# A change to a kernel

A Trainium2 kernel in Tile. Each change is traced through the code before it is run; then its result is given, and at the end why.

## The inputs

From the reference program:

~~~python
D_MODEL = 1024
BATCH = 1
SEQ = 256
DEPTH = 2
N_EVEN = (DEPTH + 1) // 2
N_ODD = DEPTH // 2
A_QK_DIM = 64
A_V_DIM = 2 * A_QK_DIM
A_WIDTH = D_MODEL // 2
A_HEADS = A_WIDTH // A_V_DIM
ROPE_DIM = A_QK_DIM // 4
ROPE_THETA = 500000.0
Q_BLOCK = 128
B_WIDTH = D_MODEL // 2
B_HEADS = 8
B_HEAD_DIM = B_WIDTH // B_HEADS
CONV_WIDTH = 4
LRU_C = 8.0
IN_WIDTH = 3 * A_WIDTH + 2 * B_WIDTH
POOL_WINDOWS = (2, 4, 8, 16)
POOL_GROUPS = len(POOL_WINDOWS)
POOL_GROUP_DIM = D_MODEL // POOL_GROUPS
FFN_DIM = 2816
N_EXPERTS = 8
TOP_K = 2
EXPERT_DIM = 3584
NORM_EPS = 1e-6
SUBLN_EPS = 1e-5
kernel_name = "hybrid_diffattn_rglru_pool_moe"
~~~

The reference program's inputs, by name, type and shape:

~~~text
x: float32 [1, 256, 1024]
ln_mix_even: float32 [1, 1024]
w_in_even: float32 [1, 1024, 2560]
lam_q1: float32 [1, 64]
lam_k1: float32 [1, 64]
lam_q2: float32 [1, 64]
lam_k2: float32 [1, 64]
subln_g: float32 [1, 128]
conv_w: float32 [1, 4, 512]
conv_b: float32 [1, 512]
rg_wa: float32 [1, 8, 64, 64]
rg_ba: float32 [1, 8, 64]
rg_wx: float32 [1, 8, 64, 64]
rg_bx: float32 [1, 8, 64]
rg_lam: float32 [1, 512]
w_out_even: float32 [1, 1024, 1024]
ln_ffn_even: float32 [1, 1024]
ffn_wg: float32 [1, 1024, 2816]
ffn_wu: float32 [1, 1024, 2816]
ffn_wd: float32 [1, 2816, 1024]
ln_mix_odd: float32 [1, 1024]
pool_w: float32 [1, 4, 256, 256]
pool_scale: float32 [1, 1024]
ln_ffn_odd: float32 [1, 1024]
router_w: float32 [1, 1024, 8]
moe_wg: float32 [1, 8, 1024, 3584]
moe_wu: float32 [1, 8, 1024, 3584]
moe_wd: float32 [1, 8, 3584, 1024]
final_g: float32 [1024]
~~~

## The kernel

This version passes the check below. Parts that the changes do not touch are left out, as marked.

~~~python
import math
from contextlib import ExitStack
import numpy as np
import concourse.bass as bass
import concourse.tile as tile
from concourse import mybir
from concourse._compat import with_exitstack
F32 = mybir.dt.float32
F32R = mybir.dt.float32r
BF16 = mybir.dt.bfloat16
I32 = mybir.dt.int32
U32 = mybir.dt.uint32
AF = mybir.ActivationFunctionType
OP = mybir.AluOpType
AX = mybir.AxisListType
P = 128
S = 256
D = 1024
KD = D // P
NT = S // P
W = 2048
H = 4
FFN = 2816
FC = FFN // 256
E = 8
ED = 3584
# ... lines 27 to 33 stand in the diff
HALLEY = math.sqrt(3 / 8)
LAM_INIT = 0.8 - 0.6 * math.exp(-0.3 * 0)
C_MASK, C_TRI, C_ONE, C_IOTA, C_ROPE, C_BAND = 0, 128, 256, 384, 512, 576
NB = 3 * 4 * P
C_END = C_BAND + NB
# ... lines 39 to 46 stand in the diff
    act, dve, pool, pe, sp = nc.scalar, nc.vector, nc.gpsimd, nc.tensor, nc.sync
    ctx.enter_context(tc.manual_schedule())
    keep = ctx.enter_context(tc.tile_pool(name="keep", bufs=1))
    raws = ctx.enter_context(tc.tile_pool(name="raws", bufs=RA))
    halves = ctx.enter_context(tc.tile_pool(name="halves", bufs=HB))
    ps = ctx.enter_context(tc.tile_pool(name="ps", bufs=1, space=bass.MemoryType.PSUM))
    def bank(tag, name):
        return ps.tile([P, 512], F32, tag=tag, name=name, bufs={"acc": 4, "gu": 3, "tp": 1}[tag])
    h = keep.tile([P, NT, D], F32, name="h")
    cs = keep.tile([P, C_BAND], F32, name="cs")
    pr = keep.tile([P, Q_END], F32, name="pr")
    act.dma_start(pr, prm)
    sp.dma_start(h[:, :, 0:512], x.rearrange("(t p) d -> p t d", p=P)[:, :, 0:512])
    ident = pr[:, Q_ID:Q_ID + P]
    junk = keep.tile([P, D // 2], BF16, name="junk")
    warm = keep.tile([P, 2], F32, name="warm")
    pool.memset(warm, 0.0)
    dve.memset(junk, 0.0)
    act.activation(warm, warm, AF.Copy)
    def keep_warm(n, src):
        b = bank("gu", "warm")
        for _ in range(n):
            pe.matmul(b[:, 0:src.shape[-1]], src[:, 0:P], src, start=True, stop=True)
    keep_warm(WARM[2], junk)
# ... lines 71 to 78 left out
    for n in range(E * EC + 1):
        if n < E * EC:
# ... lines 81 to 83 left out
    raw, split, at = {}, {}, {"load": 0, "piece": 0}
    slots = [raws] * RA
    class Again:
        def __init__(self, t):
            self.t = t
        def tile(self, *a, **k):
            return self.t
    def more_slots(new):
        slots[:0] = new
    def load_to(n):
        while at["load"] < min(n, len(order)):
# ... lines 95 to 100 left out
            for a in range(cut):
                if i == 0 and a:
                    sp.dma_start(h[:, :, 512:1024], x.rearrange("(t p) d -> p t d", p=P)[:, :, 512:1024])
                s_ = slice(a * W // cut, (a + 1) * W // cut)
# ... lines 105 to 109 left out
    def split_half(i, a, eng=None):
        if i >= len(order) or (i, a) in split:
            return
        s_ = slice(a * W // 2, (a + 1) * W // 2)
        r = raw[i][:, s_]
        hi, lo = split[i, a] = [halves.tile([P, W // 2], F32R, tag=tag, name=f"{tag}{i}{a}") for tag in ("hi", "lo")]
        act.activation(hi, r, AF.Copy)
        (eng or (pool if on_pool(i, a) else dve)).tensor_tensor(lo, r, hi.bitcast(F32), op=OP.subtract)
# ... lines 118 to 120 left out
    def run_quarters(parts, splits, jobs, eng):
        for q, mms in enumerate(parts):
# ... lines 123 to 126 left out
            for job in jobs.get(q + 0.5, ()):
# ... lines 128 to 131 left out
    def run_piece(products, jobs=None, when=(0, 2), eng=None):
        i = at["piece"]
        at["piece"] += 1
        width, mms = products
        mms = mms(blocks(i, width))
        n = len(mms) // 4
        load_to(i + 1 + len(slots))
        run_quarters([mms[q * n:(q + 1) * n] for q in range(4)], {q: [(i + 2, a)] for a, q in enumerate(when)}, jobs or {}, eng)
    def run_two(products, jobs):
        i = at["piece"]
        at["piece"] += 2
        m = [mms(blocks(i + j, width)) for j, (width, mms) in enumerate(products)]
        n = len(m[0]) // 2
        load_to(i + 1 + len(slots))
        run_quarters([m[j][a * n:(a + 1) * n] for a in range(2) for j in range(2)],
                     {2 * j + a: [(i + 2 + j, a)] for j in range(2) for a in range(2)}, jobs, None)
    def halve(dh, dl, src, scale=None):
        if scale is None:
            act.activation(dh, src, AF.Copy)
            dve.tensor_sub(dl, src, dh.bitcast(F32))
        else:
            act.activation(dh, src, AF.Copy, scale=scale)
            dve.scalar_tensor_tensor(dl, src, scale, dh.bitcast(F32), op0=OP.mult, op1=OP.subtract)
    nwt = keep.tile([P, 2, 8], F32, name="nwt")
    def rstd_steps(dst, v_):
        t_ = nwt[:, 1, 0:v_.shape[-1]]
        return [lambda: dve.tensor_scalar(dst.bitcast(I32), v_.bitcast(I32), -0.5, float(0x5F1FFFF9), op0=OP.mult, op1=OP.add),
                lambda: dve.scalar_tensor_tensor(t_, dst, -0.703952253, dst, op0=OP.mult, op1=OP.mult),
                lambda: dve.tensor_mul(t_, t_, v_),
                lambda: dve.scalar_tensor_tensor(dst, t_, 0.703952253 * 2.38924456, dst, op0=OP.add, op1=OP.mult),
                lambda: dve.scalar_tensor_tensor(t_, dst, HALLEY, dst, op0=OP.mult, op1=OP.mult),
                lambda: dve.tensor_mul(t_, t_, v_),
                lambda: dve.scalar_tensor_tensor(t_, t_, -1.25 / HALLEY, t_, op0=OP.add, op1=OP.mult),
                lambda: dve.scalar_tensor_tensor(dst, t_, 1.875, dst, op0=OP.add, op1=OP.mult)]
# ... lines 166 to 174 stand in the diff
    def finish_rs():
        for step in rs_steps():
            step()
    def new_xt(name):
        return [keep.tile([P, KD, S], F32R, tag="x" + p, name=name + p, bufs=2) for p in "hl"]
    def transpose_pair(kk):
        b = bank("gu", f"xt{kk}").rearrange("p (k s) -> p k s", k=2)
        for k2 in range(2):
            for t in range(NT):
                k = 2 * kk + k2
                pe.transpose(b[:, k2, t * P:(t + 1) * P], h[:, t, k * P:(k + 1) * P], ident)
        return b
    def halve_pair(kk, b, dst, gain, between=None):
        ks = [(2 * kk + k2, b[:, k2, :]) for k2 in range(2)]
        for k, src in ks:
            act.activation(dst[0][:, k, :], src, AF.Copy, scale=gain[:, k:k + 1])
        for k, src in ks:
            dve.scalar_tensor_tensor(dst[1][:, k, :], src, gain[:, k:k + 1], dst[0][:, k, :].bitcast(F32),
                                     op0=OP.mult, op1=OP.subtract)
# ... lines 194 to 197 left out
    rsr = keep.tile([P, S], F32, name="rsr")
    def rs_row_a(p):
        rows_["dg"] = p.tile([P, NT, P], F32, tag="dg", name="dg", bufs=1)
        for t in range(NT):
            dve.tensor_scalar(rows_["dg"][:, t, :], ident, rs[:, t:t + 1], None, op0=OP.mult)
    def rs_row_b():
        b = bank("tp", "rsr")
        for t in range(NT):
            pe.matmul(b[:, t * P:(t + 1) * P], cs[:, C_ONE:C_ONE + P], rows_["dg"][:, t, :], start=True, stop=True)
        act.activation(rsr, b[:, 0:S], AF.Copy)
    load_to(2)
    rows_ = {}
    with tc.tile_pool(name="mix", bufs=1) as mx:
# ... lines 211 to 222 left out
        for kk in range(2):
# ... lines 224 to 238 left out
        st = mx.tile([P, 8, 4], F32, name="st")
# ... lines 240 to 297 left out
        def conv(ch):
            act.activation(cv[:, ch, :], xb[:, ch, 4:], AF.Identity, bias=pr[:, Q_CB + ch:Q_CB + ch + 1],
                           scale=pr[:, Q_CW + 12 + ch:Q_CW + 13 + ch])
# ... lines 301 to 338 left out
        def rope(t, a):
            r0 = C_ROPE + t * 32
# ... lines 341 to 380 left out
        def scores_c(g):
            t, h0, hs = GROUPS[g]
            nk = (t + 1) * P
            for i in range(hs):
                e = es[t, h0 + i] = mx.tile([P, 2, S], F32, name="ex", bufs=4)
                for m in range(2):
                    c = 4 * m + h0 + i
                    act.activation(e[:, m, 0:nk], sb[g][m][:, i * nk:(i + 1) * nk], AF.Exp, bias=nmx[:, t, c:c + 1],
                                   scale=0.125, accum_out=sums[:, t, c:c + 1])
# ... lines 390 to 421 left out
        def values_b(t):
            for hd in range(H):
                act.activation(junk[:, 0:P], ob[t][:, hd * P:(hd + 1) * P], AF.Square,
                               accum_out=nrm[:, 0, 4 * t + hd:4 * t + hd + 1])
# ... lines 426 to 450 left out
        F = lambda f, *a: (lambda: f(*a))
# ... lines 452 to 455 left out
        bq = [bank("acc", f"q{t}") for t in range(NT)]
        run_piece(tokens(bq, 0), {0: [F(xb_out, 0, x0[0][:, 0:S]), F(xb_out, 1, x0[1][:, 0:S])],
                                  1: [F(conv, 0), F(xb_out, 2, x1[:, 0, :]), F(xb_out, 3, x1[:, 1, :])],
                                  2: [F(conv, 1)], 2.5: [prepare_more, prepare_b], 3: [F(conv, 2)]})
        run_piece(tokens(bq, 1), {0: [F(conv, 3)], 2: [F(gates_a, 0, 0)], 2.5: [prepare_c], 3: [F(gates_b, 0, 0)]})
        bk = [bank("acc", f"k{t}") for t in range(NT)]
        run_piece(tokens(bk, 0), {0: [F(qk_out, bq, 0, 0), F(rope, 0, 0), F(qk_out, bq, 0, 1), F(rope, 1, 0),
# ... lines 463 to 465 left out
        run_piece(tokens(bk, 1), {1: [F(qkT_a, 0, 0)], 2: [F(qkT_a, 0, 1), F(qkT_b, 0, 0)], 3: [F(qkT_b, 0, 1), lru_b]})
        g0, g1 = ch_bank("g0"), ch_bank("g1")
        run_piece(channels(g0), {0: [F(qk_out, bk, 1, 0), F(rope, 0, 1), F(qk_out, bk, 1, 1), F(rope, 1, 1)], 1: [lru_c],
                                 3: [lru_d, F(qkT_a, 1, 0)]})
        run_piece(channels(g1), {0: [F(qkT_a, 1, 1), F(qkT_b, 1, 0), F(qkT_b, 1, 1), F(gb_a, g0[:, 0, :], 0), F(gb_a, g0[:, 1, :], 1)],
                                 1: [F(gb_b, 0)],
                                 2: [F(scores_a, 0), F(gb_b, 1)], 3: [F(scores_b, 0)]})
        bv = [bank("acc", f"v{t}") for t in range(NT)]
        run_piece(tokens(bv, 0), {0: [F(gb_a, g1[:, 0, :], 2), F(gb_a, g1[:, 1, :], 3)], 0.5: [F(scores_a, 1), F(scores_c, 0)],
                                  1: [F(scores_b, 1)], 2.5: [F(scores_c, 1), F(scores_d, 0)], 3: [F(scores_a, 2)]})
        run_piece(tokens(bv, 1), {0: [F(weights_a, 0), F(scores_b, 2)],
                                  0.5: [F(scores_c, 2), F(scores_d, 1), F(weights_b, 0, dve.tensor_copy)],
                                  1: [F(gb_b, 2)], 2.5: [F(scores_d, 2), F(gb_b, 3)]})
        late_jobs[0] = {0: [F(weights_a, 1), F(v_out, bv, 0), F(v_out, bv, 1)], 1: [F(weights_b, 1, act.copy), F(weights_a, 2)],
                        2: [F(values_a, 0), F(weights_b, 2, act.copy)], 3: [F(values_b, 0), F(values_a, 1)]}
        late_jobs[1] = {0: [F(values_b, 1), values_c], 2: [F(values_d, 0), F(values_d, 1)],
                        3: [F(outT_a, 0), F(outT_a, 1), F(outT_b, 0), F(outT_b, 1)]}
        acc, het = {}, {}
        def out_products(pc):
            if pc == 0:
                for n in range(2):
                    for t in range(NT):
                        acc[t, n] = bank("acc", f"wo{t}{n}")
            k0 = (4, 6, 0, 2)[pc]
            return 512, lambda w: [(acc[t, n], mt[t_][:, k0 + k, t * P:(t + 1) * P], w(2 * n + k)[u],
                                    pc == 0 and k == 0 and i == 0, pc == 3 and k == 1 and i == 2)
                                   for n in range(2) for t in range(NT) for k in range(2) for i, (u, t_) in enumerate(PARTS)]
        for pc in range(2):
# ... lines 494 to 502 stand in the diff
        dve.tensor_add(hv, hv, acc[t, n])
    def norm_pair(kk, gain, dst, between=()):
        halve_pair(kk, transpose_pair(kk), dst, gain, between)
    run_piece(out_products(2))
# ... lines 507 to 514 stand in the diff
    cnt = late.tile([P, E], F32, name="cnt")
    most = late.tile([P, 1], I32, name="most")
# ... lines 517 to 543 stand in the diff
        i8 = iota[:, 0:E]
        for t in range(NT):
            dve.tensor_tensor(lower[:, t], i8.rearrange("p (a b) -> p a b", a=1).to_broadcast([P, E, E]),
                              i8.rearrange("p (a b) -> p a b", b=1).to_broadcast([P, E, E]), op=OP.is_lt)
    def scale_pool(a):
        v_ = raw[MOE0 - 1][:, a * W // 2:(a + 1) * W // 2].rearrange("p (g k c) -> p g k c", g=2, k=2)
        for k in range(2):
            pool.tensor_tensor(v_[:, :, k, :], v_[:, :, k, :], rows_["ps"][:, a], op=OP.mult)
    def gate_up(bs, first):
        if first:
            return P, lambda w: [(bs[g], w(2 * k + g)[u], xt[t_][:, k, :], k == 0 and i == 0, k == KD - 1 and i == 2)
                                 for k4 in range(2) for g in range(2) for i, (u, t_) in enumerate(PARTS)
                                 for k in range(4 * k4, 4 * k4 + 4)]
        return P, lambda w: [(bs[g], w(KD * g + k)[u], xt[t_][:, k, :], k == 0 and i == 0, k == KD - 1 and i == 2)
                             for g in range(2) for i, (u, t_) in enumerate(PARTS) for k in range(KD)]
    def down(c):
        ht = het.pop(c)
        if c == 0:
            for n in range(2):
                for t in range(NT):
                    acc[t, n] = bank("acc", f"dn{t}{n}")
        return 512, lambda w: [(acc[t, n], ht[t_][:, k, t * P:(t + 1) * P], w(2 * n + k)[u], c == 0 and k == 0 and i == 0,
                                c == FC - 1 and k == 1 and i == 2)
                               for n in range(2) for t in range(NT) for k in range(2) for i, (u, t_) in enumerate(PARTS)]
    def hidden(j, bs, eng=pool):
        c, k = divmod(j, 2)
        if k == 0:
            het[c] = [work.tile([P, 2, S], F32R, name=n, bufs=2) for n in ("heth", "hetl")]
        th_, tl_ = het[c]
        gu = work.tile([P, 2, S], F32, name="gu_", bufs=1)
        sg = work.tile([P, S], F32, name="sg", bufs=1)
        he = work.tile([P, S], F32, name="he", bufs=1)
        for g in range(2):
            dve.tensor_tensor(gu[:, g, :], bs[g], rsr, op=OP.mult)
        act.activation(sg, gu[:, 0, :], AF.Silu)
        eng.tensor_tensor(he, sg, gu[:, 1, :], op=OP.mult)
        act.activation(th_[:, k, :], he, AF.Copy)
        eng.tensor_tensor(tl_[:, k, :], he, th_[:, k, :].bitcast(F32), op=OP.subtract)
# ... lines 582 to 584 left out
    first = [[bank("acc", f"gu{j}{g}")[:, 0:S] for g in range(2)] for j in range(2)]
    run_two([gate_up(bs, True) for bs in first],
            {0: [load_late], 1: [F(norm_pair, 2, lnf, xt), F(norm_pair, 3, lnf, xt)], 1.5: [F(squares, 0)], 2.5: [F(squares, 1)],
             3.5: [finish_rs, F(rs_row_a, work)]})
    for j in range(2, 2 * FC):
        b = bank("gu", f"gu{j}")
        bs = [b[:, g * S:(g + 1) * S] for g in range(2)]
        if j == 2:
            jobs = {2: [rs_row_b], 3.5: [F(hidden, 0, first[0], dve)]}
        elif j == 3:
            jobs = {0.5: [F(hidden, 1, first[1], dve)], 2.5: [F(hidden, 2, prev)]}
        else:
            jobs = {0.5: [F(hidden, j - 1, prev)]}
        if j == 5:
            jobs[1] = [bands]
        if j == 2 * FC - 1:
            jobs[2] = [F(scale_pool, 0), F(scale_pool, 1)]
        run_piece(gate_up(bs, False), jobs)
        prev = bs
        if j == 2 * FC - 1:
            more_slots([Again(keep.tile([P, W], F32, tag="xl", name="spare", bufs=2))])
        if j % 2:
            run_piece(down(j // 2 - 1), {0: [F(hidden, j, bs, dve)]} if j == 2 * FC - 1 else None)
    xp = new_xt("xp")
    lno = pr[:, Q_LNO:Q_LNO + 8]
    steps = rs_steps()
    run_piece(down(FC - 1), {1.5: [F(add_half, 0, 0)], 2: [F(squares, 0, (0,))], 2.5: [F(add_half, 0, 1)],
                             3: [F(squares, 0, (1,)), F(add_half, 1, 0), F(squares, 1, (0,))]}, (0,), pool)
    tb = [transpose_pair(kk) for kk in range(2)]
    add_half(1, 1)
    tb.append(transpose_pair(2))
    halve_pair(0, tb[0], xp, lno)
    squares(1, (1,))
    halve_pair(1, tb[1], xp, lno, steps)
    halve_pair(2, tb[2], xp, lno, steps)
    for step in steps:
# ... lines 621 to 628 stand in the diff
            pz[t, n] = bank("acc", f"pw{t}{n}")
    pool_products = 256, lambda w: [(pz[t, n][:, g2 * 256:(g2 + 1) * 256], xp[t_][:, 4 * n + 2 * g2 + k2, t * P:(t + 1) * P],
                                     w(4 * n + 2 * g2 + k2)[u], k2 == 0 and i == 0, k2 == 1 and i == 2)
                                    for n in range(2) for t in range(NT) for g2 in range(2) for k2 in range(2)
                                    for i, (u, t_) in enumerate(PARTS)]
    def mixed_out(t, n):
        ns = slice(n * 512, (n + 1) * 512)
        halve(hh[:, t, ns], hl[:, t, ns], pz[t, n], rs[:, t:t + 1])
    def band(t, n):
        b = pd[t, n] = bank("acc", f"pd{t}{n}")
        for g2 in range(2):
            g = 2 * n + g2
            gs = slice(g * 256, (g + 1) * 256)
            if t == 0:
                terms = ((bah[:, 0, g, :], hh[:, 0, gs]), (bah[:, 0, g, :], hl[:, 0, gs]), (bal[:, g, :], hh[:, 0, gs]))
            else:
                terms = ((bah[:, 1, g, :], hh[:, 0, gs]), (bah[:, 1, g, :], hl[:, 0, gs]),
                         (bah[:, 2, g, :], hh[:, 1, gs]), (bah[:, 2, g, :], hl[:, 1, gs]))
            for i, (l, r) in enumerate(terms):
                pe.matmul(b[:, g2 * 256:(g2 + 1) * 256], l, r, start=i == 0, stop=i == len(terms) - 1)
    def band_out(t, n):
        hv = h[:, t, n * 512:(n + 1) * 512]
# ... lines 651 to 696 stand in the diff
    dve.tensor_tensor(ahead[:, :, :, 1, :], other, own, op=OP.is_gt)
    dve.tensor_tensor(ahead[:, :, :, 0, :], ahead[:, :, :, 0, :], lower, op=OP.mult)
    dve.tensor_reduce(rank, ahead, axis=AX.XY, op=OP.add)
    dve.tensor_scalar(mskb, rank, 1.5, None, op0=OP.is_lt)
    pp_ = bank("acc", "pos")
    pe.matmul(pp_[:, 0:E], trib[:, 0, :], mskb[:, 0, :], start=True, stop=True)
    pe.matmul(pp_[:, E:2 * E], trib[:, 1, :], mskb[:, 0, :], start=True, stop=False)
    pe.matmul(pp_[:, E:2 * E], trib[:, 0, :], mskb[:, 1, :], start=False, stop=True)
    for t in range(NT):
# ... lines 706 to 713 stand in the diff
        dve.tensor_scalar(sgn, rank, 0.0, 2.0, op0=OP.is_equal, op1=OP.mult)
        dve.tensor_sub(sgn, sgn, mskb)
        dve.tensor_mul(tmp8, sgn, lg)
        dve.tensor_reduce(gt[:, 0], tmp8, axis=AX.X, op=OP.add)
        dve.tensor_mul(gt[:, 0], gt[:, 0], rs)
    def slot_scalars_b():
        act.activation(gt[:, 1], gt[:, 0], AF.Tanh, scale=0.5)
        one8 = cs[:, C_ONE:C_ONE + E]
        for t in range(NT):
            dve.tensor_scalar(sc4[:, t, :, 0], one8, rs[:, t:t + 1], None, op0=OP.mult)
        for t in range(NT):
            dve.scalar_tensor_tensor(sc4[:, t, :, 1], one8, rs[:, t:t + 1], sc4[:, t, :, 0].bitcast(F32), op0=OP.mult, op1=OP.subtract)
        for t in range(NT):
            dve.scalar_tensor_tensor(cmb[:, t, :], sgn[:, t, :], gt[:, 1, t:t + 1], mskb[:, t, :], op0=OP.mult, op1=OP.add)
        for t in range(NT):
            dve.tensor_scalar(tmp8[:, t, :], cmb[:, t, :], rs[:, t:t + 1], 0.5, op0=OP.mult, op1=OP.mult)
        dve.tensor_copy(sc4[:, :, :, 2], tmp8)
        dve.tensor_sub(sc4[:, :, :, 3], tmp8, sc4[:, :, :, 2].bitcast(F32))
    def counted():
# ... lines 733 to 784 stand in the diff
    def down_products(bs, ht, first, last):
        return 512, lambda w: [(bs[j], ht[t_][:, k, :], w(2 * j + k)[u], first and k == 0 and i == 0, last and k == 1 and i == 2)
                               for j in range(2) for k in range(2) for i, (u, t_) in enumerate(PARTS)]
    def expert_down(n):
        e, c = divmod(n, EC)
        if c == 0:
            ycc[e] = [bank("acc", f"y{e}{i}") for i in range(2)]
# ... lines 792 to 799 stand in the diff
        b = bank("tp", f"mt{n}").rearrange("p (k s) -> p k s", k=4)
        for k2 in range(2):
            pe.transpose(b[:, k2, :], het[n][:, k2 * P:(k2 + 1) * P], ident)
        het[n] = b
    def expert_hidden_c(n):
        b = het[n]
        het[n] = [work.tile([P, 2, P], F32R, name=t_, bufs=2) for t_ in ("heth", "hetl")]
        halve(*het[n], b[:, 0:2, :])
# ... lines 808 to 817 stand in the diff
    N = E * EC
    last = len(order) - 1
    for n in range(N):
        e, c = divmod(n, EC)
        jobs = [{}, {}, {}]
        def do(piece, q, f, *a):
            jobs[piece].setdefault(q, []).append(F(f, *a))
        if n == 0:
            for kk in range(2, 4):
                do(0, 0, gather_b, 0, kk)
                do(0, 0, gather_c, 0, kk)
            do(0, 1, finish_rs)
            do(0, 2.5, slot_scalars_a)
            do(1, 0.5, slot_scalars_b)
        if n == 1:
            do(0, 1, slots_b, 0)
            do(0, 1.5, expert_hidden_a, 0, e, prev)
            do(1, 1, expert_hidden_b, 0)
            do(1, 2, expert_hidden_c, 0)
        elif n:
# ... lines 838 to 844 stand in the diff
            do(1, 1, scatter_b, e - 1, 0, 0)
            do(1, 3, scatter_b, e - 1, 0, 1)
            do(2, 1, scatter_a, e - 1, 1, ycc[e - 1][1])
# ... lines 848 to 867 stand in the diff
            do(2, 3, expert_hidden_c, n)
            do(2, 3, split_half, last, 0)
            do(2, 3, split_half, last, 1)
        if n:
            run_piece(expert_down(n - 1), jobs[2])
        prev = b
    e = E - 1
    def norm_out(scattered=lambda j, t: None):
        hg = raws.tile([P, W], F32, tag="raw", name="ho").rearrange("p (t d) -> p t d", t=NT)
        for j in range(2):
# ... lines 878 to 885 stand in the diff
            for t in range(NT):
                if t:
                    act.activation(hg[:, t, js], hg[:, t, js], AF.Copy, scale=rs[:, t:t + 1])
                else:
                    dve.tensor_scalar(hg[:, t, js], hg[:, t, js], rs[:, t:t + 1], None, op0=OP.mult)
                sp.dma_start(out[t * P:(t + 1) * P, js], hg[:, t, js])
    rows_["fg"] = raws.tile([P, W], F32, tag="raw", name="fg")[:, 0:D]
    sp.dma_start(rows_["fg"], row[:, R_FG:R_FG + D].to_broadcast([P, D]))
    run_piece(expert_down(N - 1), {2.5: [F(scatter_a, e, 0, ycc[e][0], halves)]})
    scatter_a(e, 1, ycc[e][1], halves)
    norm_out(lambda j, t: scatter_b(e, j, t))
    def whole(src, width):
        r = raws.tile([P, W], F32, tag="raw", name="over")
        sp.dma_start(r, src)
        n = W // 2 // width
        parts = []
        for a in range(2):
            s_ = slice(a * W // 2, (a + 1) * W // 2)
            hi, lo = (halves.tile([P, W // 2], F32R, tag=tag, name="over" + tag) for tag in ("hi", "lo"))
            act.activation(hi, r[:, s_], AF.Copy)
            dve.tensor_tensor(lo, r[:, s_], hi.bitcast(F32), op=OP.subtract)
            parts.append((hi, lo))
        return lambda b: [x_[:, b % n * width:(b % n + 1) * width] for x_ in parts[b // n]]
    def run(products, src):
        width, mms = products
# ... lines 911 to 940 stand in the diff
                run(expert_gate_up(b, xe[0], a), m_gu[(e * EC + c) * 2 + a])
            expert_hidden_a(0, 0, b)
            expert_hidden_b(0)
            expert_hidden_c(0)
            bs = [bank("acc", f"yo{j}") for j in range(2)]
            run(down_products(bs, het.pop(0), True, True), m_dn[e * EC + c])
            for j in range(2):
                dve.tensor_add(y[:, j], y[:, j], bs[j])
        for j in range(2):
            scatter_a(0, j, y[:, j])
            for t in range(NT):
                scatter_b(0, j, t)
    many = nc.values_load(most[0:1, 0:1], min_val=0, max_val=S)
    with tc.If(many > P):
        with tc.For_i(0, E, 1) as e_:
            rest_of(e_)
        norm_out()
def constants():
    c = np.zeros((P, C_END), np.float32)
    i = np.arange(P)
    c[:, C_MASK:C_MASK + P] = np.where(i[None, :] <= i[:, None], 0.0, NEG)
# ... lines 962 to 964 left out
    inv = np.float32(500000.0) ** (-np.arange(0, 16, 2, dtype=np.float32) / np.float32(16))
    for t in range(NT):
        ang = ((i + t * P).astype(np.float32)[:, None] * inv[None, :]).astype(np.float32)
        co, si = np.cos(ang), np.sin(ang)
        c[:, C_ROPE + 32 * t:C_ROPE + 32 * t + 32] = np.concatenate([co, co, -si, si], 1)
    src, dst = np.arange(S)[:, None], np.arange(S)[None, :]
    bands = [[], [], []]
    for w in WINDOWS:
        inside = (src <= dst) & (src > dst - w)
        a = inside / np.minimum(dst + 1, w) - (src == dst)
        for i, (r, q) in enumerate(((0, 0), (0, P), (P, P))):
            bands[i].append(a[r:r + P, q:q + P])
    c[:, C_BAND:C_END] = np.concatenate(sum(bands, []), 1)
    return c
def cols(a, n):
    return np.asarray(a).reshape(n, P).T
def rows(w, k):
    kt = w.shape[0] // P
    return w.reshape(kt // k, k, P, w.shape[1]).transpose(0, 2, 1, 3).reshape(kt // k, P, -1)
def wide_rows(w):
    return w.reshape(-1, 2, P, 2, 512).transpose(0, 2, 3, 1, 4).reshape(-1, P, W)
def channel_pairs(w):
    return w.reshape(KD, P, -1, 2, P).transpose(2, 1, 3, 0, 4).reshape(-1, P, W)
def by_row(w):
    return w.reshape(-1, P, 2, KD, P).transpose(0, 1, 3, 2, 4).reshape(-1, P, W)
def layout(i):
    g = {k: np.asarray(v) for k, v in i.items()}
    prm = np.concatenate([cols(g["ln_mix_even"], 8), cols(g["ln_ffn_even"], 8), cols(g["ln_mix_odd"], 8),
# ... lines 993 to 999 stand in the diff
        for c in range(4):
            for k in range(2):
                gate[64 * k:64 * k + 64, c, n, 64 * k:64 * k + 64] = w[2 * c + k]
    wi = g["w_in_even"][0]
    q, k, v, xb, gb = (wi[:, 512 * n:512 * n + 512] for n in range(5))
    w_in = np.concatenate([by_row(channel_pairs(xb)[:1]), channel_pairs(xb)[1:]] + [rows(w, 4) for w in (q, k)]
                          + [channel_pairs(gb), rows(v, 4)], 0)
    w_out = wide_rows(g["w_out_even"][0])[[2, 3, 0, 1]]
    def pair(a, b):
        n = a.shape[-1] // 256
        both = np.stack([a.reshape(2, 4, P, n, 256), b.reshape(2, 4, P, n, 256)], 4)
        return both.transpose(3, 0, 2, 1, 4, 5).reshape(2 * n, P, W)
    both = np.stack([g[n][0].reshape(KD, P, 2 * FC, P) for n in ("ffn_wg", "ffn_wu")], 0)
    w_gu = both.transpose(3, 2, 0, 1, 4).reshape(2 * FC, P, W)
    w_gu = np.concatenate([by_row(w_gu[:2]), w_gu[2:]], 0)
    w_dn = wide_rows(g["ffn_wd"][0])
    w_pool = g["pool_w"][0].reshape(4, 2, P, 256).transpose(2, 0, 1, 3).reshape(1, P, W)
    m_gu = np.concatenate([pair(g["moe_wg"][0, e], g["moe_wu"][0, e]) for e in range(E)], 0)
    m_dn = wide_rows(g["moe_wd"][0].reshape(E * ED, D))
    rtr = g["router_w"][0].reshape(KD, P, E).transpose(1, 0, 2)
    r = {"x": g["x"][0], "cst": constants(), "prm": prm, "row": row, "gate": gate, "rtr": rtr, "w_in": w_in,
         "w_out": w_out, "w_gu": w_gu, "w_dn": w_dn, "w_pool": w_pool, "m_gu": m_gu, "m_dn": m_dn}
    return {k: np.ascontiguousarray(v) for k, v in r.items()}
def kernel(**inputs):
# ... lines 1024 to 1027 left out
    for name, a in layout(inputs).items():
        arrays[f"in_{name}"] = a
        args.append(nc.dram_tensor(f"in_{name}", a.shape, mybir.dt.from_np(a.dtype), kind="ExternalInput").ap())
    o = nc.dram_tensor("out_0", (S, D), F32, kind="ExternalOutput").ap()
# ... lines 1032 to 1034 left out
    return np.asarray(r.results[0]["out_0"]).reshape(1, S, D)
~~~

## The check

Each version is built for the chip and then run in the instruction-level simulator with its race detector on. The run must end, and the outputs must be finite and agree with the reference within bounds. A version can fail by a data race, a semaphore race, a deadlock, NaN or inf, wrong values, a read of memory that it has not written, or a refusal by the build. The simulator fills memory that was never written with NaN and refuses most reads of bytes that still belong to an earlier tile. Tile gives a tile its slot at its first write; tiles of one tag take their slots in the order in which the code first writes them, while other ready work may be reordered; a deadlock over slots is found when the kernel is built.

## Change 1, to the kernel above

~~~diff
--- before.py
+++ after.py
@@ -27,7 +27,7 @@
 EC = ED // 256
 WINDOWS = (2, 4, 8, 16)
 NEG = -1.0e30
-RA, RB, RC, HB = 5, 3, 2, 5
+RA, RB, HB = 5, 5, 5
 WARM = (10, 8, 8)
 MOE0 = 10 + 4 + 3 * FC + 1
 PARTS = ((0, 0), (0, 1), (1, 0))
@@ -39,8 +39,8 @@
 Q_LNE, Q_LNF, Q_LNO, Q_LNR, Q_SUB, Q_CW, Q_CB, Q_BA, Q_BX, Q_LAM = 0, 8, 16, 24, 32, 33, 49, 53, 57, 61
 Q_ID = 65
 Q_END = Q_ID + P
-R_OG, R_FG, R_PS, R_LQ = 0, D, 2 * D, 3 * D
-R_END = 3 * D + 256
+R_FG, R_PS, R_LQ = 0, D, 2 * D
+R_END = 2 * D + 256
 @with_exitstack
 def hybrid_kernel(ctx, tc, x, cst, prm, row, gate, rtr, w_in, w_out, w_gu, w_dn, w_pool, m_gu, m_dn, out):
     nc = tc.nc
@@ -166,9 +166,9 @@
     ssq = keep.tile([P, NT, 2], F32, name="ssq")
     rs = keep.tile([P, NT], F32, name="rs")
     idb = keep.tile([P, P], BF16, name="idb")
-    def squares(j, ts=range(NT)):
+    def squares(j, ts=range(NT), src=h):
         for t in ts:
-            act.activation(junk, h[:, t, j * 512:(j + 1) * 512], AF.Square, scale=1.0 / 32, accum_out=ssq[:, t, j:j + 1])
+            act.activation(junk, src[:, t, j * 512:(j + 1) * 512], AF.Square, scale=1.0 / 32, accum_out=ssq[:, t, j:j + 1])
     def rs_steps():
         v_ = nwt[:, 0, 0:NT]
         return [lambda: dve.scalar_tensor_tensor(v_, ssq[:, :, 0], 1e-6, ssq[:, :, 1], op0=OP.add, op1=OP.add)] + rstd_steps(rs, v_)
@@ -494,9 +494,8 @@
             run_piece(out_products(pc), late_jobs[pc])
     late = ctx.enter_context(tc.tile_pool(name="late", bufs=1))
     rawb = ctx.enter_context(tc.tile_pool(name="rawb", bufs=RB))
-    work_ctx, mid_ctx = ExitStack(), ExitStack()
+    work_ctx = ExitStack()
     work = work_ctx.enter_context(tc.tile_pool(name="work", bufs=2))
-    mid = mid_ctx.enter_context(tc.tile_pool(name="mid", bufs=1, side="right"))
     xt = new_xt("xf")
     def add_half(n, t):
         hv = h[:, t, n * 512:(n + 1) * 512]
@@ -507,8 +506,6 @@
     lnf = pr[:, Q_LNF:Q_LNF + 8]
     run_piece(out_products(3), {2.5: [F(add_half, 0, 0)], 3: [F(add_half, 0, 1), F(norm_pair, 0, lnf, xt)]})
     norm_pair(1, lnf, xt)
-    hh = late.tile([P, NT, D], F32R, name="hh")
-    hl = late.tile([P, NT, D], F32R, name="hl")
     rt_ = late.tile([P, 7, NT, E], F32, name="rt_")
     lg, rank, cmb, pos, off, tmp8, sgn = (rt_[:, i] for i in range(7))
     gt = late.tile([P, 3, NT], F32, name="gt")
@@ -517,27 +514,24 @@
     mskb = late.tile([P, NT, E], BF16, name="mskb")
     sc4 = late.tile([P, NT, E, 4], F32R, name="sc4")
     iota = cs[:, C_IOTA:C_IOTA + P]
-    trib = mid.tile([P, 2, P], BF16, name="trib")
-    ahead = mid.tile([P, NT, E, 2, E], BF16, name="ahead")
-    lower = mid.tile([P, NT, E, E], BF16, name="lower")
-    rw = mid.tile([P, KD, E], F32, name="rw")
+    trib = late.tile([P, 2, P], BF16, name="trib")
+    ahead = late.tile([P, NT, E, 2, E], BF16, name="ahead")
+    lower = late.tile([P, NT, E, E], BF16, name="lower")
+    rw = late.tile([P, KD, E], F32, name="rw")
     ba = late.tile([P, W], F32R, tag="band", name="ba").rearrange("p (b g s) -> p b g s", g=4, s=P)
     bah, bal = ba[:, 0:3], ba[:, 3]
-    def row_of(r0):
-        r = mid.tile([P, D], F32, tag="row", name=f"row{r0}")
-        sp.dma_start(r, row[:, r0:r0 + D].to_broadcast([P, D]))
-        return r
     def load_late():
         sp.dma_start(rw, rtr)
-        rows_["ps"] = row_of(R_PS).rearrange("p (a g c) -> p a g c", a=2, g=2)
-        for i in range(2):
-            t_ = mid.tile([P, (i + 1) * 512], F32, tag="hg", name=f"bnd{i}", bufs=2)
-            sp.dma_start(t_, cst[:, C_BAND + 512 * i:C_BAND + 512 * (1 + 2 * i)])
-            rows_[i] = t_
+        ps_ = late.tile([P, D], F32, tag="hl", name="ps_")
+        sp.dma_start(ps_, row[:, R_PS:R_PS + D].to_broadcast([P, D]))
+        rows_["ps"] = ps_.rearrange("p (a g c) -> p a g c", a=2, g=2)
+        bn = late.tile([P, NB], F32, tag="hh", name="bn")
+        sp.dma_start(bn, cst[:, C_BAND:C_END])
+        rows_["band"] = bn.rearrange("p (b g s) -> p b g s", g=4, s=P)
     def bands():
-        for i in range(2):
-            pool.tensor_copy(bah[:, i:1 + 2 * i], rows_[i].rearrange("p (b g s) -> p b g s", g=4, s=P))
-        pool.tensor_tensor(bal, rows_[0].rearrange("p (g s) -> p g s", g=4), bah[:, 0].bitcast(F32), op=OP.subtract)
+        for i in range(3):
+            pool.tensor_copy(bah[:, i], rows_["band"][:, i])
+        pool.tensor_tensor(bal, rows_["band"][:, 0], bah[:, 0].bitcast(F32), op=OP.subtract)
         pool.tensor_copy(trib, cs[:, C_TRI:C_TRI + 2 * P].rearrange("p (a s) -> p a s", a=2))
         for k in range(KD):
             pool.tensor_scalar(rw[:, k, :], rw[:, k, :], pr[:, Q_LNR + k:Q_LNR + k + 1], None, op0=OP.mult)
@@ -621,8 +615,9 @@
         step()
     split_half(MOE0, 1, pool)
     work_ctx.close()
-    rawc = ctx.enter_context(tc.tile_pool(name="rawc", bufs=RC))
-    more_slots([rawc] * RC)
+    work = ctx.enter_context(tc.tile_pool(name="experts", bufs=2))
+    more_slots([work.tile([P, W], F32, tag="y", name="once1", bufs=1)])
+    hh, hl = (late.tile([P, NT, D], F32R, tag=t_, name=t_) for t_ in ("hh", "hl"))
     pz, pd = {}, {}
     for n in range(2):
         for t in range(NT):
@@ -651,46 +646,35 @@
         dve.tensor_add(hv, hv, pd[t, n])
     run_piece(pool_products, {1: [F(norm_pair, 3, lno, xp)], 1.5: [F(mixed_out, 0, 0)],
                               2.5: [F(mixed_out, 1, 0)], 3.5: [F(mixed_out, 0, 1)]}, eng=pool)
-    rows_["og"] = row_of(R_OG)
     hT = keep.tile([P, KD, S], F32, tag="xh", name="hT", bufs=2)
-    hg = [mid.tile([P, D], F32, tag="hg", name=f"hg{t}", bufs=2) for t in range(NT)]
     mixed_out(1, 1)
     def logits(b):
         for t in range(NT):
             for k in range(KD):
                 pe.matmul(b[:, t * E:(t + 1) * E], hT[:, k, t * P:(t + 1) * P], rw[:, k, :], start=k == 0, stop=k == KD - 1)
     ones = cs[:, C_ONE:C_ONE + P].bitcast(BF16)
-    def gained(t, n):
-        ns = slice(n * 512, (n + 1) * 512)
-        pool.tensor_tensor(hg[t][:, ns], h[:, t, ns], rows_["og"][:, ns], op=OP.mult)
     for n in range(2):
         for t in range(NT):
             band(t, n)
-    more_slots([Again(late.tile([P, W], F32, tag="band", name="spare2"))])
+    more_slots([Again(late.tile([P, W], F32, tag=t_, name="spare" + t_)) for t_ in ("band", "hl")]
+               + [late.tile([P, W], F32, tag="hh", name="once2")])
     load_to(MOE0 + 2 + len(slots))
     for t in range(NT):
         band_out(t, 0)
-    for t in range(NT):
-        gained(t, 0)
     tb = [transpose_pair(kk) for kk in range(2)]
     act.copy(hT[:, 0:2, :], tb[0])
     for t in range(NT):
         band_out(t, 1)
-    for t in range(NT):
-        gained(t, 1)
     dve.tensor_copy(hT[:, 2:4, :], tb[1])
     tb = [transpose_pair(kk) for kk in range(2, 4)]
     act.copy(hT[:, 4:6, :], tb[0])
     dve.tensor_copy(hT[:, 6:8, :], tb[1])
     lgb = bank("tp", "lg")
     logits(lgb)
-    more_slots([keep.tile([P, W], F32, tag="xh", name="once", bufs=2)])
+    more_slots([Again(keep.tile([P, W], F32, tag="xh", name="spare3", bufs=2))])
     load_to(MOE0 + 2 + len(slots))
     keep_warm(WARM[0], ones)
     squares(0)
-    for t in range(NT):
-        act.activation(hh[:, t, 0:512], hg[t][:, 0:512], AF.Copy)
-        dve.tensor_sub(hl[:, t, 0:512], hg[t][:, 0:512], hh[:, t, 0:512].bitcast(F32))
     dve.tensor_copy(lg, lgb[:, 0:NT * E].rearrange("p (t e) -> p t e", t=NT))
     other, own = (lg.rearrange("p t (a b) -> p t a b", **{n: 1}).to_broadcast([P, NT, E, E]) for n in "ab")
     dve.tensor_tensor(ahead[:, :, :, 0, :], other, own, op=OP.is_equal)
@@ -706,8 +690,6 @@
         pe.matmul(pp_[:, 2 * E:3 * E], trib[:, 1, :], mskb[:, t, :], start=t == 0, stop=t == NT - 1)
     keep_warm(WARM[1], ones)
     dve.tensor_scalar(off, mskb, 512.0, -512.0, op0=OP.mult, op1=OP.add)
-    for t in range(NT):
-        act.activation(hh[:, t, 512:1024], hg[t][:, 512:1024], AF.Copy)
     squares(1)
     def slot_scalars_a():
         dve.tensor_copy(cnt, pp_[:, 2 * E:3 * E])
@@ -733,52 +715,61 @@
         dve.tensor_reduce(gt[:, 2, 0:1], cnt, axis=AX.X, op=OP.max)
         dve.tensor_copy(most, gt[:, 2, 0:1])
     xe = [keep.tile([P, 2, KD, P], F32R, tag="x" + "hl"[i], name=f"xe{i}", bufs=2) for i in range(2)]
+    lnr = pr[:, Q_LNR:Q_LNR + 8]
     selT, scl, sel = {}, {}, {}
-    def gather_a(p):
-        s_ = sel[p] = late.tile([P, NT, 2, P], F32R, tag="sel", name="sel")
-        for t in range(NT):
-            for i in range(2):
-                dve.tensor_scalar(s_[:, t, i, :], iota, pos[:, t, 2 * p + i:2 * p + i + 1], None, op0=OP.is_equal)
+    def gather_a(e):
+        s_ = sel[e] = late.tile([P, NT, P], F32R, tag="sel", name="sel", bufs=2)
+        for t in range(NT):
+            dve.tensor_scalar(s_[:, t, :], iota, pos[:, t, e:e + 1], None, op0=OP.is_equal)
     gb_ = {}
-    def gather_b(p, kk):
-        gb_[p, kk] = [bank("acc", f"xe{p}{kk}{i}").rearrange("p (k e s) -> p k e s", k=2, e=2) for i in range(2)]
-        for b, src in zip(gb_[p, kk], (hh, hl)):
-            for k2 in range(2):
-                k = 2 * kk + k2
-                for t in range(NT):
-                    pe.matmul(b[:, k2], src[:, t, k * P:(k + 1) * P], sel[p][:, t], start=t == 0, stop=t == NT - 1)
-    def gather_c(p, kk):
-        if p == 1 and kk == 0:
-            xe.append(keep.tile([P, 2, KD, P], F32R, tag="xh", name="xe2", bufs=2))
-        for u, copy in enumerate((act.copy, dve.tensor_copy)):
-            for i in range(2):
-                copy(xe[(2 * p + i) % 3][:, u, 2 * kk:2 * kk + 2, :], gb_[p, kk][u][:, :, i, :])
-    def slots_a(p):
-        b = bank("tp", f"st{p}").rearrange("p (e s) -> p e s", e=2)
-        for i in range(2):
+    def gather_b(e, kk, s_=None):
+        s_ = (sel[e] if s_ is None else s_).bitcast(F32)
+        b = gb_[kk] = bank("acc", f"xe{kk}").rearrange("p (k s) -> p k s", s=P)
+        for k2 in range(2):
+            k = 2 * kk + k2
             for t in range(NT):
-                pe.transpose(b[:, i, t * P:(t + 1) * P], sel[p][:, t, i, :].bitcast(F32), ident)
-        selT[p] = work.tile([P, 2, S], F32R, name="selT", bufs=2)
-        act.copy(selT[p], b)
-    def slots_b(p):
-        b = bank("tp", f"sl{p}")
-        for i in range(2):
-            for t in range(NT):
-                pe.matmul(b[:, 4 * i:4 * i + 4], sel[p][:, t, i, :], sc4[:, t, 2 * p + i, :], start=t == 0, stop=t == NT - 1)
-        s2 = scl[p] = work.tile([P, 4, 3], F32, name="scl", bufs=2)
-        dve.tensor_copy(s2[:, :, 0:2], b[:, 0:8].rearrange("p (a b) -> p a b", b=2))
+                pe.matmul(b[:, k2], h[:, t, k * P:(k + 1) * P], s_[:, t], start=t == 0, stop=t == NT - 1)
+    def gather_c(e, kk):
+        x_ = xe[e % 2]
+        for k2 in range(2):
+            k = 2 * kk + k2
+            act.activation(x_[:, 0, k, :], gb_[kk][:, k2], AF.Copy, scale=lnr[:, k:k + 1])
+            dve.scalar_tensor_tensor(x_[:, 1, k, :], gb_[kk][:, k2], lnr[:, k:k + 1], x_[:, 0, k, :].bitcast(F32),
+                                     op0=OP.mult, op1=OP.subtract)
+    yt = {}
+    def slots_a(e, s_=None):
+        b = bank("tp", f"st{e}")
+        for t in range(NT):
+            pe.transpose(b[:, t * P:(t + 1) * P], (sel[e] if s_ is None else s_)[:, t, :].bitcast(F32), ident)
+        if not yt:
+            yt[0] = work.tile([P, 4, 512], F32R, tag="y", name="yt", bufs=1)
+        selT[e] = yt[0][:, 2, e % 2 * S:(e % 2 + 1) * S]
+        act.copy(selT[e], b[:, 0:S])
+    def slots_b(e, s_=None, s4=None):
+        b = bank("tp", f"sl{e}")
+        for t in range(NT):
+            pe.matmul(b[:, 0:4], (sel[e] if s_ is None else s_)[:, t, :], sc4[:, t, e, :] if s4 is None else s4[:, t, :],
+                      start=t == 0, stop=t == NT - 1)
+        s2 = scl[e] = work.tile([P, 2, 3], F32, tag="scl", name="scl", bufs=2)
+        dve.tensor_copy(s2[:, :, 0:2], b[:, 0:4].rearrange("p (a b) -> p a b", b=2))
         dve.tensor_tensor(s2[:, :, 2], s2[:, :, 0], s2[:, :, 1], op=OP.add)
     yparts, ycc = {}, {}
     def scatter_a(e, n, y, pool_=None):
-        tiles = yparts[e, n] = [(pool_ or work).tile([P, 512], F32R, tag=t_, name=t_, bufs=1) for t_ in ("yh", "yl")] \
-            if pool_ is None else [pool_.tile([P, W // 2], F32R, tag=t_, name="y" + t_)[:, 0:512] for t_ in ("hi", "lo")]
-        halve(*tiles, y)
+        yparts[e, n] = [yt[0][:, i] for i in range(2)] if pool_ is None else \
+            [pool_.tile([P, W // 2], F32R, tag=t_, name="y" + t_)[:, 0:512] for t_ in ("hi", "lo")]
+        halve(*yparts[e, n], y)
+    ho = {}
     def scatter_b(e, n, t):
         b = bank("acc", f"sc{t}{n}")
         for i in range(2):
-            pe.matmul(b, selT[e // 2][:, e % 2, t * P:(t + 1) * P], yparts[e, n][i], start=i == 0, stop=i == 1)
-        hv = h[:, t, n * 512:(n + 1) * 512]
-        dve.tensor_add(hv, hv, b)
+            pe.matmul(b, selT[e][:, t * P:(t + 1) * P], yparts[e, n][i], start=i == 0, stop=i == 1)
+        src = ho.get(0, h)
+        if 1 not in ho:
+            ho[1] = late.tile([P, NT, D], F32, tag="hh", name="ho")
+        ns = slice(n * 512, (n + 1) * 512)
+        dve.tensor_add(ho[1][:, t, ns], src[:, t, ns], b)
+        if (e, n, t) == (0, 1, 1):
+            ho[0] = ho[1]
     def expert_gate_up(b, x_, a):
         return 512, lambda w: [(b, x_[:, t_, 4 * a + k], w(k)[u], 4 * a + k == 0 and i == 0, 4 * a + k == KD - 1 and i == 2)
                                for k in range(4) for i, (u, t_) in enumerate(PARTS)]
@@ -792,8 +783,8 @@
         return down_products(ycc[e], het.pop(n), c == 0, c == EC - 1)
     def expert_hidden_a(n, e, b):
         sg = work.tile([P, 256], F32, name="sg", bufs=1)
-        he = het[n] = work.tile([P, 256], F32, name="he", bufs=1)
-        s2 = scl[e // 2][:, 2 * (e % 2):2 * (e % 2) + 2, 2]
+        he = het[n] = sg
+        s2 = scl[e][:, :, 2]
         act.activation(sg, b[:, 0:256], AF.Silu, scale=s2[:, 0:1])
         dve.scalar_tensor_tensor(he, sg, s2[:, 1:2], b[:, 256:512], op0=OP.mult, op1=OP.mult)
     def expert_hidden_b(n):
@@ -808,10 +799,6 @@
     split_half(MOE0 + 2, 0, pool)
     dve.tensor_add(pos, off, pp_[:, 0:2 * E].rearrange("p (t e) -> p t e", t=NT))
     gather_a(0)
-    for t in range(NT):
-        dve.tensor_sub(hl[:, t, 512:1024], hg[t][:, 512:1024], hh[:, t, 512:1024].bitcast(F32))
-    mid_ctx.close()
-    work = ctx.enter_context(tc.tile_pool(name="experts", bufs=2, side="right"))
     for kk in range(2):
         gather_b(0, kk)
         gather_c(0, kk)
@@ -838,7 +825,6 @@
             do(0, 1, expert_hidden_b, n - 1)
             do(0, 2, expert_hidden_c, n - 1)
         if n == 2:
-            do(1, 1, slots_a, 0)
             do(2, 1, counted)
         if c == 1 and e > 0:
             do(0, 1, scatter_a, e - 1, 0, ycc[e - 1][0])
@@ -848,20 +834,19 @@
         if c == 2 and e > 0:
             do(0, 3, scatter_b, e - 1, 1, 0)
             do(1, 1, scatter_b, e - 1, 1, 1)
-        if e % 2 and e + 1 < E and 4 <= c < 11:
-            p = (e + 1) // 2
+        if c == 10:
+            do(2, 1, slots_a, e)
+        if e + 1 < E and 4 <= c < 11:
             if c == 4:
-                do(2, 2, gather_a, p)
+                do(2, 2, gather_a, e + 1)
             elif c < 9:
-                do(1, 2, gather_b, p, c - 5)
-                do(2, 0, gather_c, p, c - 5)
+                do(1, 2, gather_b, e + 1, c - 5)
+                do(2, 0, gather_c, e + 1, c - 5)
             elif c == 9:
-                do(1, 1, slots_a, p)
-            else:
-                do(1, 1, slots_b, p)
+                do(1, 1, slots_b, e + 1)
         b = bank("gu", f"mg{n}")
-        run_piece(expert_gate_up(b, xe[e % 3], 0), jobs[0])
-        run_piece(expert_gate_up(b, xe[e % 3], 1), jobs[1], (0, 2) if n < N - 1 else ())
+        run_piece(expert_gate_up(b, xe[e % 2], 0), jobs[0])
+        run_piece(expert_gate_up(b, xe[e % 2], 1), jobs[1], (0, 2) if n < N - 1 else ())
         jobs[2].setdefault(0, []).insert(0, F(expert_hidden_a, n, e, b))
         if n == N - 1:
             do(2, 2, expert_hidden_b, n)
@@ -878,8 +863,8 @@
             js = slice(j * 512, (j + 1) * 512)
             for t in range(NT):
                 scattered(j, t)
-                squares(j, (t,))
-                pool.tensor_tensor(hg[:, t, js], h[:, t, js], rows_["fg"][:, js], op=OP.mult)
+                squares(j, (t,), ho[0])
+                pool.tensor_tensor(hg[:, t, js], ho[0][:, t, js], rows_["fg"][:, js], op=OP.mult)
         finish_rs()
         for j in range(2):
             js = slice(j * 512, (j + 1) * 512)
@@ -911,30 +896,18 @@
         for dst, l, r, start, stop in mms(whole(src, width)):
             pe.matmul(dst, l, r, start=start, stop=stop)
     def rest_of(e):
-        s_ = late.tile([P, NT, 2, P], F32R, tag="sel", name="sel")
+        s_ = late.tile([P, NT, P], F32R, tag="sel", name="sel", bufs=2)
         s4 = work.tile([P, NT, 4], F32R, name="s4", bufs=1)
         y = rawb.tile([P, W], F32, tag="raw", name="y")[:, 0:D].rearrange("p (j c) -> p j c", j=2)
-        selT[0] = work.tile([P, 2, S], F32R, tag="selT", name="selT", bufs=2)
-        s2 = scl[0] = work.tile([P, 4, 3], F32, tag="scl", name="scl", bufs=2)
         dve.memset(y, 0.0)
         for t in range(NT):
-            dve.tensor_scalar(s_[:, t, 0, :], iota, pos[:, t, bass.ds(e, 1)], -128.0, op0=OP.subtract, op1=OP.is_equal)
+            dve.tensor_scalar(s_[:, t, :], iota, pos[:, t, bass.ds(e, 1)], -128.0, op0=OP.subtract, op1=OP.is_equal)
             dve.tensor_copy(s4[:, t, :], sc4[:, t, bass.ds(e, 1), :].bitcast(F32))
-        for k in range(KD):
-            for u, src in enumerate((hh, hl)):
-                b = bank("acc", "xo")[:, 0:P]
-                for t in range(NT):
-                    pe.matmul(b, src[:, t, k * P:(k + 1) * P], s_[:, t, 0, :], start=t == 0, stop=t == NT - 1)
-                (dve.tensor_copy if u else act.copy)(xe[0][:, u, k, :], b)
-        b = bank("tp", "so")
-        for t in range(NT):
-            pe.transpose(b[:, t * P:(t + 1) * P], s_[:, t, 0, :].bitcast(F32), ident)
-        act.copy(selT[0][:, 0, :], b[:, 0:S])
-        b = bank("tp", "s4")
-        for t in range(NT):
-            pe.matmul(b[:, 0:4], s_[:, t, 0, :], s4[:, t, :], start=t == 0, stop=t == NT - 1)
-        dve.tensor_copy(s2[:, 0:2, 0:2], b[:, 0:4].rearrange("p (a b) -> p a b", b=2))
-        dve.tensor_tensor(s2[:, 0:2, 2], s2[:, 0:2, 0], s2[:, 0:2, 1], op=OP.add)
+        for kk in range(KD // 2):
+            gather_b(0, kk, s_)
+            gather_c(0, kk)
+        slots_a(0, s_)
+        slots_b(0, s_, s4)
         with tc.For_i(0, EC, 1) as c:
             b = bank("gu", "go")
             for a in range(2):
@@ -993,7 +966,7 @@
                           cols(g["ln_ffn_odd"], 8),
                           cols(g["subln_g"], 1), cols(g["conv_w"], 16), cols(g["conv_b"], 4), cols(g["rg_ba"], 4),
                           cols(g["rg_bx"], 4), cols(g["rg_lam"], 4), np.eye(P, dtype=np.float32)], 1)
-    row = np.concatenate([g["ln_ffn_odd"].ravel(), g["final_g"].ravel(), g["pool_scale"].ravel(),
+    row = np.concatenate([g["final_g"].ravel(), g["pool_scale"].ravel(),
                           g["lam_q1"].ravel(), g["lam_q2"].ravel(), g["lam_k1"].ravel(), g["lam_k2"].ravel()])[None]
     gate = np.zeros((P, 4, 2, P), np.float32)
     for n, w in enumerate((g["rg_wa"][0], g["rg_wx"][0])):
~~~

### Trace

1. The diff in order.
 - Constants: RB 3→5, RC gone; `R_OG` leaves `row`.
 - `squares` gains `src`.
 - Pool `mid` is removed; trib, ahead, lower and rw move to `late`.
 - `hh`/`hl` become tags shared by bn/ps_, the pooled halves, raw slots and `ho`.
 - `bands` reads one tile of 1536 columns.
 - `experts` opens in place of work/rawc; `once1` uses tag "y". The gained/hg code goes away.
 - Two Again spares and `once2` are added; the xh tile becomes an Again.
 - Gather works per expert from `h`; `xe` is two deep; `selT` and the y halves live in `yt`; sums go to `ho`.
 - `he` aliases `sg`; the job timetable and `rest_of` follow. The layout drops a row.

2. Does the row layout agree? `R_FG, R_PS, R_LQ = 0, D, 2 * D`, and the array is final_g, pool_scale, then the lambdas. Width 2D+256 matches. No printed read of `R_OG` is left.

3. Tags "hh" and "hl". bn is 6 KiB and ps_ 4 KiB, in slots of 8 KiB. `bands` runs at j=5 and reads `rows_["band"][:, i]`, shape [P,4,128], equal to `bah[:, i]`. `scale_pool` reads ps_ at j=21, before `mixed_out` first writes hl. Then come once2/sparehl, after all `band` matmuls. Each successor's first write follows its predecessor's last access in code, so slot waits point backwards only.

4. Space, in bytes, rounding tiles up to 32.
 - keep: h 8192, cs 2304, pr 800, junk 1024, warm 32, nwt 64, ssq 32, rs 32, idb 256, rsr 1024, xh/xl 32768: 46528.
 - raws 40960 and halves 40960: 128448.
 - late: rt_ 448, gt/cnt/most 96, mskb 32, sc4 256, trib 512, ahead 512, lower 256, rw 256, three 8 KiB tags 24576, sel 2048: 28992, running total 157440.
 - rawb 40960: 198400.
 - experts: y 8192, sg 1024, scl 64, s4 32, het 4096: 13408, total 211808.
 - The FFN `work` phase: het 8192, gu_ 2048, sg 1024, he 1024, dg 1024: 13312, total 211712.
 The Trainium skill's SBUF page leaves about 208 KiB after the descriptor scratch, so about 1 KiB remains. The old peak by the same sum: 128448 + 27456 + 40960 + 14496 = 211360. Growth is 448 bytes. The sum fits on the printed tiles; small tiles in omitted lines could only narrow the margin.

5. Raw slots. The body of `load_to` is partly left out; its use implies that a bare tile serves once and an Again or a pool rotates. Slots before the pool piece: 5+5+1=11. With once1 there are 12, so piece MOE0-1 calls `load_to(MOE0+12)`: two loads, once1 first. Eleven remain. Adding band, hl and once2 gives 14, and `load_to(MOE0+16)` makes four loads: the three new ones, then a slot whose piece MOE0 is already split. After once2 leaves, 13 remain; spare3 makes 14, and `load_to(MOE0+2+14)` loads nothing.

6. Does the idle spare3 upset tag "xh"? Its first write comes at i=MOE0+2, after `gather_c(0, 0)` writes xe0. At that time xp and hT are the two holders, both with their last reads already issued (pool products, `logits`). xe0 takes one slot and spare3 the other, and nobody needs a third, since xe2 is gone. In "xl" the permanent spare holds one slot and xe1 follows xp's low half. No cycle arises.

7. once1 against yt (tag "y", one buffer): once1 holds about piece MOE0+10, split near MOE0+8. yt is first written by `slots_a(0)` at c=10, about piece MOE0+31. once2 against `ho` (tag "hh"): once2 holds about MOE0+14, while ho is first written at e=1, c=1. Both gaps are wide.

8. Gather arithmetic. `h` (F32) is stationary and `s_.bitcast(F32)` moving, so dtypes match; output [128,128] fits `b[:, k2]` in one bank. Each k2 group completes both t terms before the next start; the PSUM page says a start clears bits, not data, so group 0 survives. `gather_c` scales by `lnr[:, k:k+1]` on ACT, and DVE forms the remainder with only one PSUM tensor. That gives h·gain split in two, as the old hh/hl did.

9. Must `h` stay original? gather_b(1) runs in e=0, c=5..8, and gather_b(2) after expert 0 has been scattered. `dve.tensor_add(ho[1][:, t, ns], src[:, t, ns], b)` never writes h. For expert 0 the calls run (0,0), (0,1), (1,0), (1,1), with src=h; then `ho[0] = ho[1]`. All four quarters are written before expert 1 reads ho. `norm_out` uses `ho[0]` for squares and product alike.

10. Timetable. For e=0: gather_a(1) at c=4; b/c pairs at c=5..8, each in pieces 1 and 2 of one n; slots_b(1) at c=9; slots_a(0) at c=10. A middle trip, e=3: sel[4] takes the buffer of sel[2], last read by slots_a(2). xe[4%2] was last read by e=2. At e=7 the guard `if c == 10` still makes selT[7], before the last scatter. selT halves alternate by e%2; selT[e-1] is last read at c=2 of e, and its half is rewritten at c=10 of e+1. Piece 2 is skipped only for n=0, and no needed new job sits there.

11. `yt` quarters 0 and 1: scatter_a(e-1,0) at piece 0, scatter_b reads at piece 1 (q1 and q3), scatter_a(e-1,1) at piece 2. The rewrite follows the reads in code, so Tile orders it. Slice [2] is 512 wide, which holds two selT of 256.

12. Does `he = sg` lose data? DVE writes elementwise over its own input at equal addresses. hidden_b(n) transposes it at piece 0, q1 of n+1, before hidden_a(n+1) at piece 2. For n=0 the order is hidden_a at 1.5, hidden_b in piece 1, hidden_a(1) in piece 2.

13. PSUM: initial gathers use one acc bank each, with pos alive. The fourth gather can take xe0's bank, freed by `gather_c(0, 0)`. Later, two ycc banks plus one gather bank stay within four.

14. `rest_of`: gather_b reads the untouched h; slots_a finds yt nonempty and writes selT[0]; slots_b receives s4 and fills scl[0] as [P,2,3], which hidden_a reads as `scl[e][:, :, 2]`. scatter_b finds ho[0]. No name is missing.

15. Weighing: no fault appears. The riskiest new access is the late gather from h during scattering, closed by the add into `ho[1]`; SBUF is tight, with about 1 KiB counted free. The forecast is a pass, with refusal for space as the main remaining risk.

Verdict before the run: it passes the check (chance of passing: 82 in 100).

### Result

The version passed the check.

## Why change 1 passed

A near version deadlocked:

~~~text
DeadlockException: Deadlock detected!
Tile ho_12681 (needed by I-12682, InstTensorTensor from kernel.py::770) is waiting for a slot of tag 'hh' of pool 'late' (bufs=1); all of that tag's slots are held by ho_4664.
If the tiles on a line above must be live at the same time, raise bufs= for their tag or give some of them another tag.
  line 1005, in kernel: with tile.TileContext(nc) as tc:
~~~

From that version to this one:

~~~diff
--- before.py
+++ after.py
@@ -765,5 +765,5 @@
             pe.matmul(b, selT[e][:, t * P:(t + 1) * P], yparts[e, n][i], start=i == 0, stop=i == 1)
         src = ho.get(0, h)
-        if (e, n, t) == (0, 0, 0):
+        if 1 not in ho:
             ho[1] = late.tile([P, NT, D], F32, tag="hh", name="ho")
         ns = slice(n * 512, (n + 1) * 512)
~~~

The version holds because `scatter_b` creates the accumulator once, under `if 1 not in ho:`. Tag "hh" of pool `late` has one slot. `scatter_b` is traced again inside `rest_of`, which calls `scatter_b(0, j, t)` with the literal expert 0.

In the near version the test was `(e, n, t) == (0, 0, 0)`. It is true on the main path and again for that fallback call. By then `ho[0]` is the first `ho`, so `src = ho.get(0, h)` picks it. The new tile's first write is `dve.tensor_add(ho[1][:, t, ns], src[:, t, ns], b)`, which reads the old tile. `ho_12681` therefore needs the slot that `ho_4664` holds, and the holder cannot be released before the instruction that waits. The message names both tiles, the tag and `bufs=1`; that the waiting I-12682 is this add follows from the code.

With `if 1 not in ho:` the fallback adds in place. There `(0, 1, 1)` only reassigns `ho[0]` to the same tile. On the main path the first `ho` reads `h`, from `keep`, so that write competes with no older `ho`. The deciding rule, one slot per tag with a wait for its holder, is in the message; the double call is in the code.

On a chip. No chip run of this version is shown, and a pass in the simulator leaves that open.

The trace in hindsight. The forecast was right. Steps 9 and 14 carried it: step 9 kept `h` intact for later gathers, and step 14 followed `rest_of` into `scatter_b`. Step 14 stopped at "scatter_b finds ho[0]" and did not ask whether a second `ho` would be allocated on tag "hh", the place where the near version broke. Step 7 treated that tag only against once2. The byte sums 211808 and 211712 and the growth of 448 all recount. Step 5 rested on the left-out body of `load_to`, and step 4 on omitted lines holding no large tile. The pass settles both doubts as far as build and simulator go.

To carry over. When a helper allocates a tile on a single-buffer tag under a test on its arguments, check every caller, fallback paths included, for a second match while the older tile is still an input of the new tile's first write.
